# A change to a kernel

A Trainium2 kernel in Tile. Each change is traced through the code before it is run; then its result is given, and at the end why.

## The inputs

From the reference program:

~~~python
D_MODEL = 2048
BATCH = 1
SEQ = 256
DEPTH = 1
N_MEM = 256
RET_HEADS = 8
RET_QK_DIM = 128
RET_V_DIM = 256
D_RET_QK = RET_HEADS * RET_QK_DIM
D_RET_V = RET_HEADS * RET_V_DIM
RET_CHUNK = 128
RNN_WIDTH = D_MODEL
RNN_BLOCKS = 16
RNN_BLOCK = RNN_WIDTH // RNN_BLOCKS
RNN_CONV = 4
RG_C = 8.0
XA_HEADS = 4
XA_HEAD_DIM = D_MODEL // XA_HEADS
D_FF = 5632
FFN_CONV = 3
ROPE_BASE = 10000.0
NORM_EPS = 1e-6
GN_EPS = 1e-5
MAX_POS_OFFSET = 1024
kernel_name = "hybrid_retention_rglru_gated_merge"
~~~

The reference program's inputs, by name, type and shape:

~~~text
x: float32 [1, 256, 2048]
mem: float32 [1, 256, 2048]
positions: int32 [1, 256]
norm_mix_w: float32 [1, 2048]
w_in: float32 [1, 2048, 14336]
ret_gn_w: float32 [1, 2048]
rnn_conv_w: float32 [1, 4, 2048]
rnn_conv_b: float32 [1, 2048]
rg_w_a: float32 [1, 16, 128, 128]
rg_b_a: float32 [1, 2048]
rg_w_x: float32 [1, 16, 128, 128]
rg_b_x: float32 [1, 2048]
rg_lambda: float32 [1, 2048]
w_proj_ret: float32 [1, 2048, 2048]
w_proj_rnn: float32 [1, 2048, 2048]
w_mix_out: float32 [1, 2048, 2048]
norm_xa_w: float32 [1, 2048]
norm_mem_w: float32 [1, 2048]
xa_w_q: float32 [1, 2048, 2048]
xa_w_k: float32 [1, 2048, 2048]
xa_w_v: float32 [1, 2048, 2048]
xa_w_o: float32 [1, 2048, 2048]
norm_ffn_w: float32 [1, 2048]
ffn_w_up: float32 [1, 2048, 11264]
ffn_conv_w: float32 [1, 3, 11264]
ffn_conv_b: float32 [1, 11264]
ffn_w_down: float32 [1, 5632, 2048]
final_norm_w: float32 [2048]
~~~

## The kernel

This version passes the check below.

~~~python
from contextlib import ExitStack
import numpy as np
import concourse.bass as bass
import concourse.tile as tile
from concourse import mybir
from concourse._compat import with_exitstack
F32 = mybir.dt.float32
F32R = mybir.dt.float32r
I32 = mybir.dt.int32
AF = mybir.ActivationFunctionType
ALU = mybir.AluOpType
AX = mybir.AxisListType
P = 128
D = 2048
S = 256
NT = D // P
HEADS = 8
DK = 128
DV = 256
XH = 4
XD = D // XH
FF = 5632
NF = FF // P
BW = 512
KC = 4
KH = 2
RAW_BUFS = 3
PART_BUFS = 6
AHEAD = 2
WARM = 8
URGENT = 5
EPS = 1e-6
GN_EPS = 1e-5
FF_PARTS = [4, 4, 3]
O_Q, O_K, O_V, O_G = 0, 1024, 2048, 4096
O_XR, O_YR, O_GA, O_GB = 6144, 8192, 10240, 12288
C_ID, C_INVF, C_SIGN, C_DEC = 0, 128, 129, 130
C_WIDTH = 130 + HEADS * S
def constants():
    c = np.zeros((P, C_WIDTH), np.float32)
    c[:, C_ID : C_ID + P] = np.eye(P, dtype=np.float32)
    half = DK // 2
    inv = np.float32(10000.0) ** (
        -np.arange(half, dtype=np.float32) * np.float32(2.0) / np.float32(DK)
    )
    c[:, C_INVF] = np.concatenate([inv, inv])
    c[:, C_SIGN] = np.where(np.arange(P) < half, 1.0, -1.0)
    rel = np.arange(S, dtype=np.float64)[None, :] - np.arange(P, dtype=np.float64)[:, None]
    for h in range(HEADS):
        lg = np.log1p(-(2.0 ** (-5.0 - h)))
        dec = np.where(rel >= 0, np.exp(lg * np.maximum(rel, 0.0)), 0.0) * DK**-0.5
        c[:, C_DEC + h * S : C_DEC + (h + 1) * S] = dec
    return c
@with_exitstack
def hybrid_layer(
    ctx: ExitStack,
    tc: tile.TileContext,
    x: bass.AP,
    mem: bass.AP,
    positions: bass.AP,
    w_in: bass.AP,
    rg_w_a: bass.AP,
    rg_w_x: bass.AP,
    w_proj_ret: bass.AP,
    w_proj_rnn: bass.AP,
    w_mix_out: bass.AP,
    xa_w_q: bass.AP,
    xa_w_k: bass.AP,
    xa_w_v: bass.AP,
    xa_w_o: bass.AP,
    ffn_w_up: bass.AP,
    ffn_w_down: bass.AP,
    final_norm_w: bass.AP,
    consts: bass.AP,
    x_t: bass.AP,
    mem_t: bass.AP,
    by_feature: bass.AP,
    out: bass.AP,
):
    nc = tc.nc
    act, dve, pe, pool, sp = nc.scalar, nc.vector, nc.tensor, nc.gpsimd, nc.sync
    cp = ctx.enter_context(tc.tile_pool(name="cp", bufs=1))
    wp = ctx.enter_context(tc.tile_pool(name="wp", bufs=2))
    bp = ctx.enter_context(tc.tile_pool(name="bp", bufs=27))
    tp = ctx.enter_context(tc.tile_pool(name="tp", bufs=10))
    sp_ = ctx.enter_context(tc.tile_pool(name="sp", bufs=2))
    pm = ctx.enter_context(tc.tile_pool(name="pm", bufs=3, space=bass.MemoryType.PSUM))
    px = ctx.enter_context(tc.tile_pool(name="px", bufs=2, space=bass.MemoryType.PSUM))
    count = [0]
    def nm(s):
        count[0] += 1
        return f"{s}_{count[0]}"
    def big(shape, dt=F32, s="b"):
        return bp.tile(shape, dt, tag="big", name=nm(s))
    def tmp(s="t"):
        return tp.tile([P, 2, S], F32, tag="tmp", name=nm(s))
    def acc():
        return pm.tile([P, 2, BW], F32, tag="acc", name=nm("acc"))
    def small(shape=(P, 2, S)):
        return px.tile(list(shape), F32, tag="sm", name=nm("sm"))
    def load_rows(src, c, cs=slice(0, BW), t=None):
        if t is None:
            t = big([P, 2, BW], s="nat")
        rows = src[0].rearrange("(t p) d -> p t d", p=P)
        sp.dma_start(out=t[:, :, cs], in_=rows[:, :, c * BW + cs.start : c * BW + cs.stop])
        return t
    NF2 = 2 * NF
    pa = cp.tile([P, P], F32, name="pa")
    pb = cp.tile([P, 80], F32, name="pb")
    pf = cp.tile([P, 4, NF2], F32, name="pf")
    act.dma_start(out=pa[:, 0:16], in_=by_feature[:, 0:16])
    cid = cp.tile([P, C_DEC], F32, name="cid")
    ident = cid[:, C_ID : C_ID + P]
    invf = cid[:, C_INVF : C_INVF + 1]
    sign = cid[:, C_SIGN : C_SIGN + 1]
    ones = cp.tile([P, P], F32, name="ones")
    dve.memset(ones, 1.0)
    mhalf = cp.tile([P, 8], F32, name="mhalf")
    dve.memset(mhalf, -0.5)
    early = sp_.tile([P, 1], F32, tag="pt3", bufs=2, name="early")
    act.activation(early, ones[:, 0:1], AF.Identity, scale=ones[:, 1:2])
    warm = px.tile([P, 2, S], F32, tag="sm", name="warm")
    for _ in range(WARM):
        pe.matmul(warm[:, 0, 0:P], ones, ones, start=True, stop=True)
    w0 = w_in[0]
    plan = []
    for g in range(2):
        for c in (O_Q, O_K):
            plan += [(w0, 0, NT, c + g * BW), (w0, 0, NT, O_V + g * 1024 + (c == O_K) * BW)]
        plan += [(w0, 0, NT, O_G + g * 1024 + b * BW) for b in range(2)]
    for b in range(4):
        plan += [(w0, 0, NT, c + b * BW) for c in (O_XR, O_YR)]
    for c, w in ((O_GB, w_proj_rnn[0]), (O_GA, w_proj_ret[0])):
        for b in range(4):
            plan += [(w0, 0, NT, c + b * BW), (w, 0, NT, b * BW)]
    plan += [(w_mix_out[0], 0, NT, b * BW) for b in range(4)]
    plan += [(w, 0, NT, b * BW) for b in range(4) for w in (xa_w_k[0], xa_w_q[0])]
    plan += [(w, 0, NT, b * BW) for w in (xa_w_v[0], xa_w_o[0]) for b in range(4)]
    b0 = 0
    for nb_ in FF_PARTS:
        for b in range(b0, b0 + nb_):
            plan += [(ffn_w_up[0], 0, NT, c + b * BW) for c in (0, FF)]
        plan += [(ffn_w_down[0], b0 * BW, 4 * nb_, b * BW) for b in range(4)]
        b0 += nb_
    stream = [(w, row + k * P, c) for w, row, nk, c in plan for k in range(0, nk, KC)]
    ahead, taken, gemms = [], [0], [0]
    xin = []
    def load_x(n):
        while len(xin) < n:
            t = big([P, 2, BW], s="nat")
            rows = x[0].rearrange("(t p) d -> p t d", p=P)
            c = len(xin) * BW
            act.dma_start(out=t, in_=rows[:, :, c : c + BW])
            xin.append(t)
    def prefetch(n):
        while len(ahead) < n and taken[0] < len(stream):
            w, row, c = stream[taken[0]]
            taken[0] += 1
            raw = wp.tile([P, KC, BW], F32, tag="raw", bufs=RAW_BUFS, name=nm("raw"))
            src = w[row : row + KC * P, c : c + BW].rearrange("(k p) n -> p k n", p=P)
            first = taken[0] == 1
            if taken[0] <= 4:
                xs.load(2 * taken[0] - 1)
            for a, b in ((0, 1), (1, 2), (2, 4)) if first else ((0, 2), (2, 4)) if taken[0] <= 3 else ((0, 4),):
                sp.dma_start(out=raw[:, a:b, :], in_=src[:, a:b, :])
                if a == 0 and taken[0] <= 4:
                    xs.load(2 * taken[0])
            if first:
                sp.dma_start(out=pa[:, 16:P], in_=by_feature[:, 16:P])
                sp.dma_start(out=cid, in_=consts[:, 0:C_DEC])
                sp.dma_start(out=pb, in_=by_feature[:, P : P + 80])
                sp.dma_start(out=pf.rearrange("p a n -> p (a n)"), in_=by_feature[:, P + 80 :])
            parts = []
            for k in range(0, KC, KH):
                if taken[0] <= 4:
                    xs[2 * (taken[0] - 1) + k // KH]
                hi = wp.tile([P, KH, BW], F32R, tag="hi", bufs=PART_BUFS, name=nm("hi"))
                lo = wp.tile([P, KH, BW], F32R, tag="lo", bufs=PART_BUFS, name=nm("lo"))
                for cs in (slice(k, k + 1), slice(k + 1, k + 2)) if first and k == 0 else (slice(k, k + KH),):
                    ds = slice(cs.start - k, cs.stop - k)
                    if first and k == 0:
                        dve.tensor_copy(hi[:, ds], raw[:, cs, :])
                    else:
                        act.copy(hi[:, ds], raw[:, cs, :])
                    dve.tensor_tensor(
                        out=lo[:, ds], in0=raw[:, cs, :], in1=hi[:, ds].bitcast(F32), op=ALU.subtract
                    )
                parts.append((hi, lo))
            ahead.append(((row, c), parts))
            if taken[0] >= 4:
                load_x(min(4, 2 * (taken[0] - 3)))
    pending, step = [], [0]
    def later(n, fn):
        pending.append((step[0] + n + 1, fn))
    def chunks(nk, w, row, c):
        w_, row_, nk_, c_ = plan[gemms[0]]
        assert (row_, nk_, c_) == (row, nk, c) and w_.tensor is w.tensor, (gemms[0], row, nk, c)
        gemms[0] += 1
        for k in range(0, nk, KC):
            prefetch(1)
            (r_, c_), parts = ahead.pop(0)
            assert (r_, c_) == (row + k * P, c)
            prefetch(AHEAD)
            yield k, parts
            step[0] += 1
            due = [p for p in pending if p[0] <= step[0]]
            pending[:] = [p for p in pending if p[0] > step[0]]
            for _, fn in due:
                fn()
    def gemm_t(w, row, st, nk, col):
        accs = [acc(), acc()]
        first = gemms[0] == 0
        phase = 0
        for k0, parts in chunks(nk, w, row, col):
            last = k0 + KC >= nk
            tiles = [(kk, j) for j in range(2) for kk in range(KC)]
            if first and k0 == 0:
                runs = [[(t, pr, kk, j) for t in (0, 1)] for pr in range(2) for kk in range(KC) for j in range(2)]
            elif last:
                runs = [[(t, pr, kk, j) for kk, j in tiles] for pr in range(2) for t in (1 - pr, pr)]
            else:
                runs = [[(t, pr, kk, j) for pr in range(2) for kk, j in tiles] for t in (phase, 1 - phase)]
                phase = 1 - phase
            for i, run in enumerate(runs):
                for t, pr, kk, j in run:
                    k = k0 + kk
                    sx = st[k // 2][:, k % 2, :]
                    part = parts[kk // KH][t][:, kk % KH, (2 * pr + j) * P : (2 * pr + j + 1) * P]
                    a = accs[pr][:, j, :]
                    if t == 1:
                        a, sx = a[:, S:BW], sx[:, 0:S]
                    pe.matmul(
                        a, part, sx, start=k == 0 and t == 0, stop=k == nk - 1 and t == 0, skip_group_check=True
                    )
                if i + 1 == len(runs) // 2 and not last:
                    st[(k0 + KC) // 2 + 1]
        return accs
    def products_n(o, sx, hi, lo, tt, start, stop):
        h = sx[:, tt * P : (tt + 1) * P]
        l = sx[:, S + tt * P : S + (tt + 1) * P]
        pe.matmul(o, h, hi, start=start, stop=False)
        pe.matmul(o, l, hi, start=False, stop=False)
        pe.matmul(o, h, lo, start=False, stop=stop)
    def gemm_n(w, row, st, nk, col):
        a = acc()
        for k0, parts in chunks(nk, w, row, col):
            for tt in range(2):
                for kk in range(KC):
                    k = k0 + kk
                    hi, lo = (t[:, kk % KH, :] for t in parts[kk // KH])
                    products_n(a[:, tt, :], st[k // 2][:, k % 2, :], hi, lo, tt, k == 0, k == nk - 1)
        return a
    def product(o, l, r, start, stop):
        for i, (a, b) in enumerate(((l[0], r[0]), (l[0], r[1]), (l[1], r[0]))):
            pe.matmul(o, a, b, start=start and i == 0, stop=stop and i == 2, skip_group_check=True)
    def halves(t, j, cs=slice(0, S)):
        return t[:, j, cs], t[:, j, S + cs.start : S + cs.stop]
    def transposed(rows):
        for k in range(0, rows.shape[2], 2 * P):
            t = small()
            for j in range(2):
                for tt in range(2):
                    pe.transpose(
                        t[:, j, tt * P : (tt + 1) * P], rows[:, tt, k + j * P : k + (j + 1) * P], ident
                    )
            yield t
    def joined(a, s="j"):
        c = tmp("c")
        o = tmp(s)
        with tc.high_priority(URGENT):
            act.copy(c, a[:, :, S:BW])
            dve.tensor_tensor(out=o, in0=a[:, :, 0:S], in1=c, op=ALU.add)
        return o
    def split_pair(src, scale=None):
        t = big([P, 2, BW], F32R, s="s")
        if scale is None:
            act.copy(t[:, :, 0:S], src)
            dve.tensor_tensor(out=t[:, :, S:BW], in0=src, in1=t[:, :, 0:S].bitcast(F32), op=ALU.subtract)
        else:
            act.mul(t[:, :, 0:S], src, scale)
            dve.scalar_tensor_tensor(
                out=t[:, :, S:BW], in0=src, scalar=scale, in1=t[:, :, 0:S].bitcast(F32),
                op0=ALU.mult, op1=ALU.subtract,
            )
        return t
    def split_rows(a, r):
        hi, lo = (big([P, 2, BW], F32R, s="v") for _ in range(2))
        for tt in range(2):
            c = r[:, tt : tt + 1]
            act.mul(hi[:, tt, :], a[:, tt, :], c)
            dve.scalar_tensor_tensor(
                out=lo[:, tt, :], in0=a[:, tt, :], scalar=c, in1=hi[:, tt, :].bitcast(F32),
                op0=ALU.mult, op1=ALU.subtract,
            )
        return hi, lo
    def split_cols(src, wcol):
        t = big([P, 2, BW], F32R, s="s")
        for j in range(2):
            act.activation(t[:, j, 0:S], src[:, j, :], AF.Identity, scale=wcol(j))
            dve.scalar_tensor_tensor(
                out=t[:, j, S:BW], in0=src[:, j, :], scalar=wcol(j), in1=t[:, j, 0:S].bitcast(F32),
                op0=ALU.mult, op1=ALU.subtract,
            )
        return t
    half_rs0 = cp.tile([P, 2], F32, name="half_rs0")
    def col(t, base):
        return lambda i: t[:, base + i : base + i + 1]
    p_mix, p_cb = col(pa, 0), col(pa, 80)
    def p_cw(i, t):
        return pa[:, 16 + i * 16 + t : 17 + i * 16 + t]
    p_xa, p_mem, p_ffn = (col(pb, b) for b in (32, 48, 64))
    def spread_tokens(r):
        diag = tmp("diag")
        bc = small((P, S))
        for tt in range(2):
            dve.tensor_scalar_mul(diag[:, 0, tt * P : (tt + 1) * P], ident, r[:, tt : tt + 1])
            pe.matmul(
                bc[:, tt * P : (tt + 1) * P], ones, diag[:, 0, tt * P : (tt + 1) * P], start=True, stop=True
            )
        act.copy(rsb, bc)
    def rsqrt_small(ap, n, scale, eps):
        v = sp_.tile([P, n], F32, tag="rv", bufs=4, name=nm("rv"))
        dve.tensor_scalar(out=v, in0=ap, scalar1=scale, scalar2=eps, op0=ALU.mult, op1=ALU.add)
        o = sp_.tile([P, n], F32, tag="ro", bufs=5, name=nm("ro"))
        pool.tensor_tensor(out=o, in0=v, in1=mhalf[:, 0:n], op=ALU.pow)
        return o
    class Pairs(list):
        def __init__(self, src, wcol):
            self.src, self.wcol, self.raw = src, wcol, []
        def load(self, n):
            while len(self.raw) < n:
                k2 = len(self.raw)
                t = tmp("xt")
                src = self.src[:, 2 * k2 : 2 * k2 + 2, :]
                if k2 == 0 and self is xs:
                    sp.dma_start(out=t[:, 0, :], in_=src[:, 0, :])
                    act.dma_start(out=t[:, 1, :], in_=src[:, 1, :])
                else:
                    sp.dma_start(out=t, in_=src)
                self.raw.append(t)
        def __getitem__(self, i):
            while len(self) <= i:
                k2 = len(self)
                self.load(min(NT // 2, k2 + 3))
                self.append(split_cols(self.raw[k2], lambda j: self.wcol(2 * k2 + j)))
            return list.__getitem__(self, i)
    xs = Pairs(x_t, p_mix)
    qacc = gemm_t(w0, 0, xs, NT, O_Q)
    posi = big([P, S], I32, s="posi")
    sp.dma_start(out=posi, in_=positions[0].partition_broadcast(P))
    def rms(rows, pin=False):
        ss = sp_.tile([P, 2, 4], F32, tag="ss0", name=nm("ss"))
        for c in range(4):
            for tt in range(2):
                junk = tp.tile([P, BW], F32, tag="tmp", name=nm("junk"))
                i = act.activation(junk, rows[c][:, tt, :], AF.Square, accum_out=ss[:, tt, c : c + 1])
                if pin:
                    tc.keep_in_program_order(i)
        var = sp_.tile([P, 2], F32, tag="var", name=nm("var"))
        dve.tensor_reduce(out=var, in_=ss, axis=AX.X, op=ALU.add)
        return rsqrt_small(var, 2, 1.0 / D, EPS)
    rs0 = rms(xin, pin=True)
    dve.tensor_scalar_mul(half_rs0, rs0, 0.5)
    rsb = cp.tile([P, S], F32, name="rsb")
    rsb2 = rsb[:, None, :].to_broadcast([P, 2, S])
    def scaled(a, s):
        z = joined(a, s)
        dve.tensor_tensor(out=z, in0=z, in1=rsb2, op=ALU.mult)
        return z
    half_gn = pb[:, 16:32]
    dve.tensor_scalar_mul(half_gn, half_gn, 0.5)
    cos = cp.tile([P, S], F32, name="cos")
    sin = cp.tile([P, S], F32, name="sin")
    TWO_PI = 2.0 * np.pi
    C1 = 6.28125
    C2 = float(np.float32(np.round((TWO_PI - C1) * 2.0**17) / 2.0**17))
    C3 = TWO_PI - C1 - C2
    MAGIC = 12582912.0
    def tables():
        spread_tokens(rs0)
        ang, turns, red = (tmp("rot")[:, 0, :] for _ in range(3))
        dve.tensor_copy(ang, posi)
        dve.tensor_scalar_mul(ang, ang, invf)
        dve.tensor_scalar(out=turns, in0=ang, scalar1=1.0 / TWO_PI, scalar2=MAGIC, op0=ALU.mult, op1=ALU.add)
        dve.tensor_scalar_add(turns, turns, -MAGIC)
        dve.scalar_tensor_tensor(out=red, in0=turns, scalar=-C1, in1=ang, op0=ALU.mult, op1=ALU.add)
        dve.scalar_tensor_tensor(out=red, in0=turns, scalar=-C2, in1=red, op0=ALU.mult, op1=ALU.add)
        dve.scalar_tensor_tensor(out=red, in0=turns, scalar=-C3, in1=red, op0=ALU.mult, op1=ALU.add)
        dve.tensor_scalar(out=red, in0=red, scalar1=3.1415925, scalar2=-3.1415925, op0=ALU.min, op1=ALU.max)
        act.activation(sin, red, AF.Sin)
        dve.scalar_tensor_tensor(out=ang, in0=red, scalar=-1.0, in1=red, op0=ALU.mult, op1=ALU.max)
        dve.tensor_scalar(out=ang, in0=ang, scalar1=-1.0, scalar2=float(np.pi / 2), op0=ALU.mult, op1=ALU.add)
        act.activation(cos, ang, AF.Sin)
        dve.scalar_tensor_tensor(out=sin, in0=sin, scalar=sign, in1=rsb, op0=ALU.mult, op1=ALU.mult)
        dve.tensor_tensor(out=cos, in0=cos, in1=rsb, op=ALU.mult)
    later(1, tables)
    def rotated(a):
        o = []
        cb = cos[:, None, :].to_broadcast([P, 2, S])
        for pr in range(2):
            q = joined(a[pr], "q")
            ta, tb = tmp("ta"), tmp("tb")
            dve.tensor_tensor(out=ta, in0=q, in1=cb, op=ALU.mult)
            for lo_, hi_ in ((0, 64), (64, 128)):
                dve.tensor_tensor(
                    out=tb[lo_:hi_], in0=q[64 - lo_ : 128 - lo_],
                    in1=sin[64 - lo_ : 128 - lo_, None, :].to_broadcast([64, 2, S]), op=ALU.mult,
                )
            dve.tensor_add(ta, ta, tb)
            o.append(split_pair(ta))
        return o
    ret = []
    def finish_head(g, hh, raw):
        for t in transposed(raw):
            ret.append(split_cols(t, lambda j: half_gn[:, g * 8 + hh * 2 + j : g * 8 + hh * 2 + j + 1]))
    def retain(g, qr, kr, vs, dec, gates):
        stats = sp_.tile([P, 8, 2], F32, tag="mv", name=nm("mv"))
        raws = []
        def scores(hh):
            sc = small((P, 384))
            k, q = kr[hh // 2], qr[hh // 2]
            product(sc[:, 0:S], halves(k, hh % 2, slice(0, P)), halves(q, hh % 2), True, True)
            late = slice(P, S)
            product(sc[:, S : S + P], halves(k, hh % 2, late), halves(q, hh % 2, late), True, True)
            pr_ = tp.tile([P, 384], F32, tag="pret", bufs=2, name=nm("pret"))
            dve.tensor_tensor(out=pr_[:, 0:S], in0=sc[:, 0:S], in1=dec[:, hh, :], op=ALU.mult)
            dve.tensor_tensor(out=pr_[:, S:384], in0=sc[:, S:384], in1=dec[:, hh, 0:P], op=ALU.mult)
            phi, plo = (tp.tile([P, 384], F32R, tag="tmp", name=nm("ps")) for _ in range(2))
            act.copy(phi, pr_)
            dve.tensor_tensor(out=plo, in0=pr_, in1=phi.bitcast(F32), op=ALU.subtract)
            later(0, lambda: values(hh, phi, plo))
        def values(hh, phi, plo):
            vc = slice((hh % 2) * DV, (hh % 2 + 1) * DV)
            v0, v1 = ([t[:, tt, vc] for t in vs[hh // 2]] for tt in range(2))
            p0, p1, p2 = ([t[:, c * P : (c + 1) * P] for t in (phi, plo)] for c in range(3))
            ro = small()
            product(ro[:, 0, :], p0, v0, True, True)
            product(ro[:, 1, :], p1, v0, True, False)
            product(ro[:, 1, :], p2, v1, False, True)
            bn = sp_.tile([P, 2, 6], F32, tag="bn", name=nm("bn"))
            rc = tmp("rc")
            act.copy(rc, ro)
            for tt in range(2):
                dve.bn_stats(out=bn[:, tt, :], in_=rc[:, tt, :])
                dve.bn_aggr(out=stats[:, 2 * hh + tt, :], in_=bn[:, tt, :])
            raws.append(rc)
            if hh == 3:
                normalise()
        def normalise():
            rstd = rsqrt_small(stats[:, :, 1], 8, 1.0, GN_EPS).rearrange("p (h t) -> p h t", t=2)
            for tt in range(2):
                dve.tensor_scalar_mul(rstd[:, :, tt], rstd[:, :, tt], rs0[:, tt : tt + 1])
            for hh in range(4):
                for tt in range(2):
                    y = raws[hh][:, tt, :]
                    dve.scalar_tensor_tensor(
                        out=y, in0=y, scalar=stats[:, 2 * hh + tt, 0:1],
                        in1=gates[hh // 2][:, tt, (hh % 2) * DV : (hh % 2 + 1) * DV],
                        op0=ALU.subtract, op1=ALU.mult,
                    )
                    act.mul(y, y, rstd[:, hh, tt : tt + 1])
                later(1 + hh // 2, lambda hh=hh: finish_head(g, hh, raws[hh]))
        for hh in range(4):
            later(hh, lambda hh=hh: scores(hh))
    for g in range(2):
        dec = big([P, 4, S], s="dec")
        vs, turned = [], []
        for b, o in enumerate((O_Q, O_K)):
            a = qacc if g == b == 0 else gemm_t(w0, 0, xs, NT, o + g * BW)
            if b == 0:
                sp.dma_start(
                    out=dec,
                    in_=consts[:, C_DEC + g * 4 * S : C_DEC + (g + 1) * 4 * S].rearrange("p (h s) -> p h s", s=S),
                )
            if g > 0:
                turned.append(rotated(a))
            v = gemm_n(w0, 0, xs, NT, O_V + g * 1024 + b * BW)
            if g == 0:
                turned.append(rotated(a))
            vs.append(split_rows(v, rs0))
        qr, kr = turned
        gates = []
        for b in range(2):
            a = gemm_n(w0, 0, xs, NT, O_G + g * 1024 + b * BW)
            t = big([P, 2, BW], s="gate")
            for tt in range(2):
                act.activation(t[:, tt, :], a[:, tt, :], AF.Tanh, scale=half_rs0[:, tt : tt + 1])
            dve.scalar_tensor_tensor(out=t, in0=t, scalar=1.0, in1=a, op0=ALU.add, op1=ALU.mult)
            gates.append(t)
        retain(g, qr, kr, vs, dec, gates)
    lam = pb[:, 0:16]
    def sm16(s):
        return cp.tile([P, 16], F32, name=s)
    lt = tmp("lt")
    l_abs, l_z, l_s, l_s2, l_p = (lt[:, 0, 16 * i : 16 * i + 16] for i in range(5))
    dve.scalar_tensor_tensor(out=l_abs, in0=lam, scalar=-1.0, in1=lam, op0=ALU.mult, op1=ALU.max)
    act.activation(l_z, l_abs, AF.Exp, scale=-1.0)
    dve.tensor_scalar_add(l_s, l_z, 2.0)
    dve.reciprocal(l_s, l_s)
    dve.tensor_mul(l_s, l_s, l_z)
    dve.tensor_mul(l_s2, l_s, l_s)
    dve.memset(l_p, 2.0 / 17.0)
    for i in range(7, -1, -1):
        dve.tensor_mul(l_p, l_p, l_s2)
        dve.tensor_scalar_add(l_p, l_p, 2.0 / (2 * i + 1))
    dve.tensor_mul(l_p, l_p, l_s)
    dve.tensor_scalar(out=l_z, in0=lam, scalar1=-1.0, scalar2=0.0, op0=ALU.mult, op1=ALU.max)
    dve.tensor_add(l_p, l_p, l_z)
    half_c, neg_half_c, half_ba, half_bx = (sm16(f"h{i}") for i in range(4))
    dve.tensor_scalar_mul(half_c, l_p, 4.0)
    dve.tensor_scalar_mul(neg_half_c, l_p, -4.0)
    dve.tensor_scalar_mul(half_ba, pa[:, 96:112], 0.5)
    dve.tensor_scalar_mul(half_bx, pa[:, 112:128], 0.5)
    K0 = float(np.sqrt(2.0 / np.pi))
    rnn = []
    def recur(b, rgw, xr, gl):
        aa, tt_, ti = big([P, 4, S], s="aa"), big([P, 4, S], s="tt"), big([P, 4, S], s="ti")
        for j in range(4):
            t = 4 * b + j
            c1 = slice(t, t + 1)
            gp = small()
            for i in range(2):
                pe.matmul(gp[:, i, :], rgw[:, i, j, :], xr[:, j, :], start=True, stop=True)
            tr = tp.tile([P, S], F32, tag="tr", bufs=2, name=nm("tr"))
            act.activation(tr, gp[:, 0, :], AF.Tanh, scale=0.5, bias=half_ba[:, c1])
            act.activation(ti[:, j, :], gp[:, 1, :], AF.Tanh, scale=0.5, bias=half_bx[:, c1])
            act.activation(aa[:, j, :], tr, AF.Exp, scale=neg_half_c[:, c1], bias=neg_half_c[:, c1])
            act.activation(tt_[:, j, :], tr, AF.Tanh, scale=half_c[:, c1], bias=half_c[:, c1])
        for pr in range(2):
            cs = slice(2 * pr, 2 * pr + 2)
            a2 = tmp("a2")
            dve.tensor_tensor(out=a2, in0=aa[:, cs, :], in1=aa[:, cs, :], op=ALU.mult)
            dve.scalar_tensor_tensor(
                out=tt_[:, cs, :], in0=a2, scalar=1.0, in1=tt_[:, cs, :], op0=ALU.add, op1=ALU.mult
            )
        act.activation(tt_, tt_, AF.Sqrt, scale=0.25)
        dve.scalar_tensor_tensor(out=ti, in0=ti, scalar=1.0, in1=xr, op0=ALU.add, op1=ALU.mult)
        dve.tensor_tensor(out=ti, in0=ti, in1=tt_, op=ALU.mult)
        for j in range(4):
            dve.tensor_tensor_scan(
                out=xr[:, j, :], data0=aa[:, j, :], data1=ti[:, j, :], initial=0.0, op0=ALU.mult, op1=ALU.add
            )
        for pr in range(2):
            o = tmp("rn")
            cs = slice(2 * pr, 2 * pr + 2)
            dve.tensor_tensor(out=o, in0=xr[:, cs, :], in1=gl[:, cs, :], op=ALU.mult)
            rnn.append(split_pair(o, 0.5))
    for b in range(4):
        rgw = big([P, 2, 4, P], s="rgw")
        for i, src in enumerate((rg_w_a, rg_w_x)):
            sp.dma_start(out=rgw[:, i], in_=src[0, 4 * b : 4 * b + 4].rearrange("g i j -> i g j"))
        xr = big([P, 4, S], s="xr")
        for pr, a in enumerate(gemm_t(w0, 0, xs, NT, O_XR + b * BW)):
            z = scaled(a, "xz")
            for j in range(2):
                t = 4 * b + 2 * pr + j
                y = xr[:, 2 * pr + j, :]
                act.activation(y, z[:, j, :], AF.Identity, scale=p_cw(3, t), bias=p_cb(t))
                for s in range(1, 4):
                    dve.scalar_tensor_tensor(
                        out=y[:, s:S], in0=z[:, j, 0 : S - s], scalar=p_cw(3 - s, t), in1=y[:, s:S],
                        op0=ALU.mult, op1=ALU.add,
                    )
        gl = big([P, 4, S], s="gl")
        for pr, a in enumerate(gemm_t(w0, 0, xs, NT, O_YR + b * BW)):
            y = scaled(a, "yz")
            y2, th = tmp("y2"), tmp("yt")
            act.activation(y2, y, AF.Square)
            dve.tensor_scalar(out=y2, in0=y2, scalar1=0.044715 * K0, scalar2=K0, op0=ALU.mult, op1=ALU.add)
            dve.tensor_tensor(out=y2, in0=y2, in1=y, op=ALU.mult)
            act.activation(th, y2, AF.Tanh)
            dve.scalar_tensor_tensor(
                out=gl[:, 2 * pr : 2 * pr + 2, :], in0=th, scalar=1.0, in1=y, op0=ALU.add, op1=ALU.mult
            )
        later(0, lambda a=(b, rgw, xr, gl): recur(*a))
    def gated(c0, w, st, b, o):
        a = gemm_n(w0, 0, xs, NT, c0 + b * BW)
        t = tp.tile([P, 2, BW], F32, tag="sig", bufs=2, name=nm("sig"))
        for tt in range(2):
            act.activation(t[:, tt, :], a[:, tt, :], AF.Tanh, scale=half_rs0[:, tt : tt + 1])
        z = gemm_n(w, 0, st, NT, b * BW)
        dve.scalar_tensor_tensor(out=o, in0=t, scalar=1.0, in1=z, op0=ALU.add, op1=ALU.mult)
        return o
    merged = []
    def turn_merged(m, pr):
        for t in transposed(m[:, :, pr * S : (pr + 1) * S]):
            merged.append(split_pair(t, 0.5))
    mb = [gated(O_GB, w_proj_rnn[0], rnn, b, big([P, 2, BW], s="mb")) for b in range(4)]
    for b in range(4):
        m = gated(O_GA, w_proj_ret[0], ret, b, big([P, 2, BW], s="m"))
        dve.tensor_add(m, m, mb[b])
        for pr in range(2):
            later(pr, lambda m=m, pr=pr: turn_merged(m, pr))
    hrow = [load_rows(x, c) for c in range(4)]
    mnat = [load_rows(mem, c) for c in range(4)]
    ms = Pairs(mem_t, p_mem)
    def residual(w, st, out, wcol, steps=None):
        ss = sp_.tile([P, 2, 4], F32, tag="ss0", name=nm("ss"))
        for b in range(4):
            if steps:
                steps(b)
            h = hrow[b]
            dve.tensor_add(h, h, gemm_n(w, 0, st, NT, b * BW))
            squares(h, ss, b)
            for pr in range(2):
                later(pr, lambda b=b, pr=pr: turn(b, pr, out, wcol))
        return ss
    def turn(b, pr, out, wcol):
        for t in transposed(hrow[b][:, :, pr * S : (pr + 1) * S]):
            out.append(split_cols(t, lambda j: wcol(4 * b + 2 * pr + j)))
    def squares(y, ss, i):
        for tt in range(2):
            square(y[:, tt, :], ss[:, tt, i : i + 1])
    def square(y, o):
        junk = tp.tile([P, BW], F32, tag="tmp", name=nm("junk"))
        act.activation(junk[:, 0 : y.shape[1]], y, AF.Square, accum_out=o)
    def rstd_rows(ss):
        var = sp_.tile([P, 2], F32, tag="var", name=nm("var"))
        dve.tensor_reduce(out=var, in_=ss, axis=AX.X, op=ALU.add)
        return rsqrt_small(var, 2, 1.0 / D, EPS)
    rsms = []
    def memory_steps(b):
        if b == 1:
            rsms.append(rms(mnat))
            later(3, lambda: spread_tokens(rsms[0]))
        if b == 3:
            ms.load(2)
            later(0, lambda: ms[0])
            later(1, lambda: ms[1])
    h1s = []
    ss1 = residual(w_mix_out[0], merged, h1s, p_xa, memory_steps)
    lscale = sp_.tile([P, 2], F32, tag="ls", name="lscale")
    dve.tensor_scalar_mul(lscale, rstd_rows(ss1), float(XD**-0.5))
    pTs, done = [], [0]
    def softmax(q, k):
        lg = small()
        for tt in range(2):
            for i in range(4):
                product(
                    lg[:, tt, :], halves(q[i // 2], i % 2, slice(tt * P, (tt + 1) * P)),
                    halves(k[i // 2], i % 2), i == 0, i == 3,
                )
        mx, nb, sm, rsm = (sp_.tile([P, 2], F32, tag=f"sx{i}", name=nm("sx")) for i in range(4))
        dve.tensor_reduce(out=mx, in_=lg, axis=AX.X, op=ALU.max)
        dve.scalar_tensor_tensor(out=nb, in0=mx, scalar=-1.0, in1=lscale, op0=ALU.mult, op1=ALU.mult)
        pr_ = tmp("prob")
        for tt in range(2):
            c1 = slice(tt, tt + 1)
            act.activation(
                pr_[:, tt, :], lg[:, tt, :], AF.Exp, scale=lscale[:, c1], bias=nb[:, c1], accum_out=sm[:, c1]
            )
        dve.reciprocal(rsm, sm)
        for tt in range(2):
            dve.tensor_scalar_mul(pr_[:, tt, :], pr_[:, tt, :], rsm[:, tt : tt + 1])
        later(1, lambda: transpose_probs(pr_))
    def transpose_probs(pr_):
        t = small()
        for kt in range(2):
            for tt in range(2):
                pe.transpose(t[:, kt, tt * P : (tt + 1) * P], pr_[:, tt, kt * P : (kt + 1) * P], ident)
        if done[0] == len(pTs):
            two = tp.tile([P, 2, BW], F32, tag="sig", bufs=2, name=nm("pT"))
            pTs.extend(two[:, i, :].rearrange("p (k s) -> p k s", s=S) for i in range(2))
        pT = pTs[done[0]]
        done[0] += 1
        act.copy(pT, t)
    for b in range(XH):
        ks = []
        for a in gemm_t(xa_w_k[0], 0, ms, NT, b * BW):
            z = joined(a, "kz")
            dve.tensor_tensor(out=z, in0=z, in1=rsb2, op=ALU.mult)
            ks.append(split_pair(z))
        qs = [split_pair(joined(a, "qz")) for a in gemm_t(xa_w_q[0], 0, h1s, NT, b * BW)]
        later(0, lambda a=(qs, ks): softmax(*a))
    osp = []
    def attend(b, v):
        phi, plo = (tp.tile([P, 2, S], F32R, tag="tmp", name=nm("ps")) for _ in range(2))
        act.copy(phi, pTs[b])
        dve.tensor_tensor(out=plo, in0=pTs[b], in1=phi.bitcast(F32), op=ALU.subtract)
        for pr in range(2):
            o = small()
            for j in range(2):
                cs = slice((2 * pr + j) * P, (2 * pr + j + 1) * P)
                for kt in range(2):
                    product(
                        o[:, j, :], [t[:, kt, cs] for t in v], (phi[:, kt, :], plo[:, kt, :]), kt == 0, kt == 1
                    )
            oc = tmp("oc")
            act.copy(oc, o)
            osp.append(split_pair(oc))
    for b in range(XH):
        v = split_rows(gemm_n(xa_w_v[0], 0, ms, NT, b * BW), rsms[0])
        later(0, lambda b=b, v=v: attend(b, v))
    h2s = []
    ss2 = residual(xa_w_o[0], osp, h2s, p_ffn)
    rs2 = rstd_rows(ss2)
    later(1, lambda: spread_tokens(rs2))
    def conv_up(c0, b, dst):
        for pr, a in enumerate(gemm_t(ffn_w_up[0], 0, h2s, NT, c0 + b * BW)):
            z = scaled(a, "uz")
            for j in range(2):
                t = c0 // P + 4 * b + 2 * pr + j
                y = dst[:, 2 * pr + j, :]
                act.activation(y, z[:, j, :], AF.Identity, scale=pf[:, 2, t : t + 1], bias=pf[:, 3, t : t + 1])
                for s in range(1, 3):
                    dve.scalar_tensor_tensor(
                        out=y[:, s:S], in0=z[:, j, 0 : S - s], scalar=pf[:, 2 - s, t : t + 1], in1=y[:, s:S],
                        op0=ALU.mult, op1=ALU.add,
                    )
    def down(b0, hid, b, final):
        n = len(hid) * 2
        h = hrow[b]
        if not final or b < 3:
            a = gemm_n(ffn_w_down[0], b0 * BW, hid, n, b * BW)
            dve.tensor_add(h, h, a)
            if final:
                finish(b)
            return
        accs = [acc(), acc()]
        parts = [p for _, ps in chunks(n, ffn_w_down[0], b0 * BW, b * BW) for p in ps]
        for tt in range(2):
            for c in range(2):
                cs = slice(c * S, (c + 1) * S)
                for k in range(n):
                    hi, lo = (t[:, k % KH, cs] for t in parts[k // KH])
                    products_n(accs[c][:, tt, 0:S], hid[k // 2][:, k % 2, :], hi, lo, tt, k == 0, k == n - 1)
                y = h[:, tt, cs]
                dve.tensor_add(y, y, accs[c][:, tt, 0:S])
                junk = tp.tile([P, S], F32, tag="tr", bufs=2, name=nm("junk"))
                dve.scalar_tensor_tensor(
                    out=junk, in0=y, scalar=1.0, in1=y, op0=ALU.mult, op1=ALU.mult,
                    accum_out=ss3[:, tt, b + c : b + c + 1],
                )
            part = sp_.tile([P, 1], F32, tag="pt3", bufs=2, name=nm("pt3"))
            dve.tensor_reduce(out=part, in_=ss3[:, tt, 0:4], axis=AX.X, op=ALU.add)
            dve.tensor_scalar(out=part, in0=part, scalar1=1.0 / D, scalar2=EPS, op0=ALU.mult, op1=ALU.add)
            r = rsqrt_small(ss3[:, tt, 4:5], 1, 1.0 / D, part)
            for c in (3, 0, 1, 2):
                y = hrow[c][:, tt, :]
                if c == 3:
                    dve.scalar_tensor_tensor(
                        out=y, in0=y, scalar=r, in1=wfin[1][:, 1, :], op0=ALU.mult, op1=ALU.mult
                    )
                elif c == 1:
                    dve.tensor_scalar_mul(y, y, r)
                else:
                    act.mul(y, y, r)
                queue = act if c == 2 else sp
                queue.dma_start(out=out[0, tt * P : (tt + 1) * P, c * BW : (c + 1) * BW], in_=y)
    ss3 = sp_.tile([P, 2, 5], F32, tag="ss3", bufs=1, name="ss3")
    def finish(b):
        for tt in range(2):
            y = hrow[b][:, tt, :]
            square(y, ss3[:, tt, b : b + 1])
            dve.tensor_tensor(out=y, in0=y, in1=wfin[b // 2][:, b % 2, :], op=ALU.mult)
    b0 = 0
    for part, nb_ in enumerate(FF_PARTS):
        final = part == len(FF_PARTS) - 1
        hid = []
        for b in range(b0, b0 + nb_):
            gt, vl = big([P, 4, S], s="fg"), big([P, 4, S], s="fv")
            conv_up(0, b, gt)
            conv_up(FF, b, vl)
            for pr in range(2):
                cs = slice(2 * pr, 2 * pr + 2)
                th, o = tmp("ft"), tmp("fo")
                act.activation(th, gt[:, cs, :], AF.Tanh, scale=0.5)
                dve.scalar_tensor_tensor(out=o, in0=th, scalar=1.0, in1=gt[:, cs, :], op0=ALU.add, op1=ALU.mult)
                dve.tensor_tensor(out=o, in0=o, in1=vl[:, cs, :], op=ALU.mult)
                hid.append(split_pair(o, 0.5))
        if final:
            wfin = []
            for i in range(2):
                t = big([P, 2, BW], s="wf")
                sp.dma_start(
                    out=t.rearrange("p a n -> p (a n)"),
                    in_=final_norm_w[i * 1024 : (i + 1) * 1024].partition_broadcast(P),
                )
                wfin.append(t)
        for b in range(4):
            down(b0, hid, b, final)
        b0 += nb_
_INS = [
    "x", "mem", "positions", "w_in", "rg_w_a", "rg_w_x", "w_proj_ret", "w_proj_rnn", "w_mix_out",
    "xa_w_q", "xa_w_k", "xa_w_v", "xa_w_o", "ffn_w_up", "ffn_w_down", "final_norm_w",
]
_BY_FEATURE = [
    "norm_mix_w", "rnn_conv_w", "rnn_conv_b", "rg_b_a", "rg_b_x",
    "rg_lambda", "ret_gn_w", "norm_xa_w", "norm_mem_w", "norm_ffn_w", "ffn_conv_w", "ffn_conv_b",
]
def kernel(**inputs):
    import concourse.bacc as bacc
    from concourse.bass_utils import run_bass_kernel_spmd
    nc = bacc.Bacc("TRN2", target_bir_lowering=False, num_devices=1, dynamic_dma_scratch_size=1024)
    arrays, args = {}, []
    given = {name: np.ascontiguousarray(inputs[name]) for name in _INS}
    given["consts"] = constants()
    for name in ("x", "mem"):
        by_feature = given[name][0].T.reshape(NT, P, S)
        given[name + "_t"] = np.ascontiguousarray(by_feature.transpose(1, 0, 2))
    columns = [np.asarray(inputs[name]).reshape(-1, P).T for name in _BY_FEATURE]
    given["by_feature"] = np.ascontiguousarray(np.concatenate(columns, axis=1))
    for name, a in given.items():
        arrays[f"in_{name}"] = a
        args.append(
            nc.dram_tensor(f"in_{name}", a.shape, mybir.dt.from_np(a.dtype), kind="ExternalInput").ap()
        )
    args.append(nc.dram_tensor("out_0", (1, S, D), F32, kind="ExternalOutput").ap())
    with tile.TileContext(nc) as tc:
        hybrid_layer(tc, *args)
    res = run_bass_kernel_spmd(nc, [arrays], core_ids=[0])
    return res.results[0]["out_0"]
~~~

## The check

Each version is built for the chip and then run in the instruction-level simulator with its race detector on. The run must end, and the outputs must be finite and agree with the reference within bounds. A version can fail by a data race, a semaphore race, a deadlock, NaN or inf, wrong values, a read of memory that it has not written, or a refusal by the build. The simulator fills memory that was never written with NaN and refuses most reads of bytes that still belong to an earlier tile. Tile gives a tile its slot at its first write; tiles of one tag take their slots in the order in which the code first writes them, while other ready work may be reordered; a deadlock over slots is found when the kernel is built.

## Change 1, to the kernel above

~~~diff
--- before.py
+++ after.py
@@ -163,12 +163,15 @@
                 xs.load(2 * taken[0] - 1)
             for a, b in ((0, 1), (1, 2), (2, 4)) if first else ((0, 2), (2, 4)) if taken[0] <= 3 else ((0, 4),):
                 sp.dma_start(out=raw[:, a:b, :], in_=src[:, a:b, :])
-                if a == 0 and taken[0] <= 4:
+                if first and a == 0:
+                    sp.dma_start(out=xs.rest[0], in_=xs.rest[1])
+                elif first and a == 1 or a == 0 and taken[0] <= 4:
                     xs.load(2 * taken[0])
-            if first:
+            if taken[0] == 5:
+                sp.dma_start(out=cid, in_=consts[:, 0:C_DEC])
                 sp.dma_start(out=pa[:, 16:P], in_=by_feature[:, 16:P])
-                sp.dma_start(out=cid, in_=consts[:, 0:C_DEC])
                 sp.dma_start(out=pb, in_=by_feature[:, P : P + 80])
+            if taken[0] == 7:
                 sp.dma_start(out=pf.rearrange("p a n -> p (a n)"), in_=by_feature[:, P + 80 :])
             parts = []
             for k in range(0, KC, KH):
@@ -334,7 +337,7 @@
                 src = self.src[:, 2 * k2 : 2 * k2 + 2, :]
                 if k2 == 0 and self is xs:
                     sp.dma_start(out=t[:, 0, :], in_=src[:, 0, :])
-                    act.dma_start(out=t[:, 1, :], in_=src[:, 1, :])
+                    self.rest = (t[:, 1, :], src[:, 1, :])
                 else:
                     sp.dma_start(out=t, in_=src)
                 self.raw.append(t)
@@ -345,7 +348,7 @@
                 self.append(split_cols(self.raw[k2], lambda j: self.wcol(2 * k2 + j)))
             return list.__getitem__(self, i)
     xs = Pairs(x_t, p_mix)
-    qacc = gemm_t(w0, 0, xs, NT, O_Q)
+    qjoin = [joined(t, "q") for t in gemm_t(w0, 0, xs, NT, O_Q)]
     posi = big([P, S], I32, s="posi")
     sp.dma_start(out=posi, in_=positions[0].partition_broadcast(P))
     def rms(rows, pin=False):
@@ -394,11 +397,11 @@
         dve.scalar_tensor_tensor(out=sin, in0=sin, scalar=sign, in1=rsb, op0=ALU.mult, op1=ALU.mult)
         dve.tensor_tensor(out=cos, in0=cos, in1=rsb, op=ALU.mult)
     later(1, tables)
-    def rotated(a):
+    def rotated(qs_):
         o = []
         cb = cos[:, None, :].to_broadcast([P, 2, S])
         for pr in range(2):
-            q = joined(a[pr], "q")
+            q = qs_[pr]
             ta, tb = tmp("ta"), tmp("tb")
             dve.tensor_tensor(out=ta, in0=q, in1=cb, op=ALU.mult)
             for lo_, hi_ in ((0, 64), (64, 128)):
@@ -466,7 +469,7 @@
         dec = big([P, 4, S], s="dec")
         vs, turned = [], []
         for b, o in enumerate((O_Q, O_K)):
-            a = qacc if g == b == 0 else gemm_t(w0, 0, xs, NT, o + g * BW)
+            a = qjoin if g == b == 0 else [joined(t, "q") for t in gemm_t(w0, 0, xs, NT, o + g * BW)]
             if b == 0:
                 sp.dma_start(
                     out=dec,
~~~

### Trace

1. The hunks in order.
 - Prefetch loop: for the first weight block, a new `sp.dma_start(out=xs.rest[0], in_=xs.rest[1])` follows `raw[:, 0:1]`, and `xs.load(2)` moves behind `raw[:, 1:2]`.
 - Constants: `cid`, `pa[:, 16:P]` and `pb` load at `taken[0] == 5`, and `pf` at `taken[0] == 7`. All four loaded at 1 before.
 - `Pairs.load`: the second half of pair 0 is stored in `self.rest` instead of being issued on the ACT queue.
 - `qacc` becomes `qjoin`, with both accumulators joined at once. This touches the pm tag "acc" (3 slots of 2 banks) and the tag "tmp" (10 slots).
 - `rotated` takes joined tiles, and the g/b loop joins directly after each `gemm_t`.

2. Is `xs.rest` set before it is read? `chunks` calls `prefetch(1)`, so `taken[0]` is 1 and `xs.load(2 * 1 - 1)` runs `load(1)`. The list is empty, so k2=0 and `self is xs`. It issues the DMA of `t[:, 0, :]`, sets `self.rest` and appends the tile. Only then does the loop over (0,1), (1,2), (2,4) start. `xs` is bound before `gemm_t` is called, and no earlier call loads it. The name exists in time.

3. The conditions, trip by trip.
 - taken=1, a=0: `first and a == 0` issues the rest. a=1: `first and a == 1` gives `load(2)`. a=2: neither branch.
 - taken=2, a=0: `load(4)`. taken=3: `load(6)`. taken=4, single piece (0,4): `load(8)`.
 - taken=5: `taken[0] <= 4` is false.

 The rest is issued exactly once. `ms` never enters the `self is xs` branch, so nothing of `ms` stays half loaded.

4. Who reads the second half of pair 0 first? `xs[0]` in the parts loop of taken=1 calls `load(3)` and then `split_cols(self.raw[0], ...)`, which reads `src[:, 1, :]` for j=1. In code order the rest DMA precedes it, so Tile sees a write followed by a read and places the wait. Both halves go to different bytes of one tile, 1 KiB each per partition, so the two DMAs need no order between them. Queue order is not relied on. The scale is `p_mix` = `pa[:, 0:16]`, still loaded at the top on ACT.

5. Constants at 5: does any code read them before that DMA is traced? The Q gemm runs as follows.
 - Chunk 0: `prefetch(1)` takes 1, pop, `prefetch(2)` takes 2 and 3.
 - Chunk 1: pop, takes 4. Chunk 2: takes 5. Chunk 3: takes 6.

 So the three DMAs are traced inside chunk 2 of Q. The reads before that are `ones`, `mhalf` and `pa[:, 0:16]`. `half_gn` (pb 16:32) is scaled after the whole Q gemm. `tables` uses `ident`, `invf` and `sign`. It is registered at step 4 by `later(1, tables)` and falls due at step 6, in the V gemm. `lam`, `half_ba`, `p_cw` and `p_cb` come after both g loops. Every read follows its write.

6. `pf` at 7: V chunk 0 pops and prefetches block 7, since `taken[0]` was 6. `taken[0]` rises by one per trip of the while loop, so the equalities 5 and 7 are each met exactly once. The first reader is `conv_up`, far later. The `pf.rearrange` write covers the whole tile, as it did.

7. Can the later constant DMAs form a wait cycle on the sync queue? In code order they stand behind raw block 5. Its slot (3 raw slots) frees when block 2 is split by `act.copy` and `tensor_tensor`. From block 4 on, the hi/lo tiles (6 slots each, 2 per block) need slots of earlier blocks, which matmuls release. Block 4's parts need block 1's slots, and block 5's need block 2's. None of these instructions needs `cid`, `pb` or `pa[16:]`. The warm matmuls use `ones`. No edge leads back.

8. Slots of "tmp" at the first gemm. First writes in code order are now xt0..xt7, c, q0, c, q1, eight junk tiles, diag, three rot, then ta, tb twice. Before, the joins came after the rot tiles. Each xt is released by its `split_cols`, so c and q0 find slots 9 and 10 or freed ones. Held until `rotated` are q0 and q1, leaving 8. Each junk tile is released after its own activation, diag after its matmul, and the rots within `tables`. The peak is 2 + 4, then 2 + 2. It fits.

9. `rms(xin, pin=True)` pins its activations in program order, and they now follow the two `act.copy(c, ...)`. Those copies wait for the Q matmuls, which wait for splits of blocks 1-4 on ACT, all earlier in code. The exact reach of `keep_in_program_order` is not printed. Program order itself contains no backward dependency here, because nothing before the junk activations reads `rs0`. `tables` reads it afterwards.

10. PSUM: Q takes two acc slots, V0 the third, and K needs two. Q's are freed by its joins, which need only the finished matmuls. Formerly they waited for `rotated`. V1 can take V0's slot, freed by `split_rows(v, rs0)`, where `rs0` depends on the input loads and `mhalf` only. 3·2 + 2 = 8 banks, unchanged. `joined` reads one PSUM input per DVE instruction, with c in SBUF.

11. The tight place is g=1, b=0. Scores 0..3 and values 0..2 fall due during the four Q chunks, so rc0, rc1, rc2 plus phi/plo of head 3 stay live: 5 slots. Do the two joins now traced together overflow? Live then are q0, q1, ta and tb, for 9 in all, with the c tiles already released by their adds. During the joins: 5 + c, q0, c, q1 = 9. ta1 and tb1 reuse what the first pair leaves: q0 frees after the sin products, tb0 after the add, ta0 after `split_pair`. All those releases come from instructions traced earlier, so the demand stays within 10 and no release waits for a later first write.

12. g=0, b=1: K's q tiles wait through V1. `tables` has already run and `retain(0)` is not yet called, so only 2 are held. The order of "big" first writes inside `rotated` is unchanged: one `split_pair` per pr.

13. Data shape: `rotated` receives a list of two [P, 2, S] F32 tiles in every case, `qjoin` or the new comprehension. `qacc` has no reader left. q is only read, by the cos product and the two 64-partition sin products, so values match the old ones. `cos` and `sin` include `rsb` and are written by `tables` at step 6, before `rotated` is traced at step 8. Comprehension variables do not leak, and `o` in the loop keeps its offset.

14. Weighing: no fault was found on any place touched. The riskiest new access is `split_cols` reading half 1 of pair 0, closed by the rest DMA issued at `first and a == 0` before `xs[0]`. Next is the "tmp" demand at g=1, closed by the count of 9 out of 10. The forecast is a pass.

Verdict before the run: it passes the check (chance of passing: 94 in 100).

### Result

The version passed the check.

## Why change 1 passed

A near version read memory that it had not written, or went out of bounds:

~~~text
RuntimeError: Attempt to read data for sbuf tensor pb_77 (id: 7) accessed memory that's uninitialized
~~~

From that version to this one:

~~~diff
--- before.py
+++ after.py
@@ -171,6 +171,6 @@
                 sp.dma_start(out=cid, in_=consts[:, 0:C_DEC])
                 sp.dma_start(out=pa[:, 16:P], in_=by_feature[:, 16:P])
+                sp.dma_start(out=pb, in_=by_feature[:, P : P + 80])
             if taken[0] == 7:
-                sp.dma_start(out=pb, in_=by_feature[:, P : P + 80])
                 sp.dma_start(out=pf.rearrange("p a n -> p (a n)"), in_=by_feature[:, P + 80 :])
             parts = []
~~~

The constants now load late, and the tightest case is `pb`. Its first reader in code order is `dve.tensor_scalar_mul(half_gn, half_gn, 0.5)`, with `half_gn = pb[:, 16:32]`, traced after the whole first Q gemm and before `tables`.

That gemm has 16/4 = 4 chunks. Chunk 0 takes blocks 1, 2 and 3 (`prefetch(1)`, then `prefetch(AHEAD)`), and chunks 1, 2 and 3 take 4, 5 and 6. So the branch `taken[0] == 5` is traced in chunk 2, ahead of the reader, and Tile tracks the read after the write. Block 7 is first taken in chunk 0 of the following V gemm, after `half_gn` has been scaled.

The near version had the `pb` DMA under `taken[0] == 7`. The read was therefore traced with no earlier write to wait for, and the run reported `pb_77` as uninitialized. Moving that one line to the branch at 5 cures it. `pf` may stay at 7, since `conv_up` reads it only in the FFN.

The rule that a read takes its dependency from writes already traced comes from how Tile tracks accesses; the message confirms the unwritten bytes. The second half of pair 0 is also safe: its DMA is traced at `first and a == 0`, before `xs[0]` calls `split_cols`.

On a chip. No chip run of this version is shown, and a pass in the simulator leaves that open.

The trace in hindsight. The forecast was right. Step 5 decided it: it counts the blocks taken per chunk and sets the `pb` load in chunk 2 against the scaling of `half_gn` after the Q gemm. Step 6 gives the matching fact that block 7 falls in the V gemm.

Step 5 is false in "The reads before that are `ones`, `mhalf`": `mhalf` is first read in `rsqrt_small`, called from `rms` after the Q gemm. Step 9 is false in "splits of blocks 1-4 on ACT": the first half of block 1 gets its `hi` by `dve.tensor_copy`, and every `lo` is made on the Vector engine. Neither touches the outcome. Step 14 ranks the pair 0 read and the slots above the `pb` margin, which the near run shows was close. Step 9 left the reach of `keep_in_program_order` open; the pass shows that the pin caused no failure in this build, not how far it reaches.

To carry over. When a constant's load is moved to a later trip of a prefetch loop, count the trips taken before each first reader is traced, including small in-place scalings placed just after the first gemm.
